# A change to a kernel

A Trainium2 kernel in raw Bass. Each change is traced through the code before it is run; then its result is given, and at the end why.

## The inputs

From the reference program:

~~~python
D_MODEL = 1024
BATCH = 1
SEQ = 512
DEPTH = 2
D_FF = 2816
D_MIX = D_MODEL
HEAD_DIM = 64
N_HEADS = 8
N_KV_HEADS = 2
GROUP = N_HEADS // N_KV_HEADS
ATTN_W = N_HEADS * HEAD_DIM
KV_W = N_KV_HEADS * HEAD_DIM
CONV_CH = D_MIX - ATTN_W
CONV_WIDTH = 31
WINDOW = 128
BLOCK = 128
ROT_DIM = HEAD_DIM // 4
ROPE_THETA = 500000.0
PLE_DIM = 256
EPS = 1e-6
IN_W = ATTN_W + 2 * KV_W + 2 * CONV_CH
SPLITS = (ATTN_W, ATTN_W + KV_W, ATTN_W + 2 * KV_W, ATTN_W + 2 * KV_W + CONV_CH)
N_GDN = 6
N_NSA = 6
N_NSA_KV = 2
NSA_REP = N_NSA // N_NSA_KV
N_SB = 4
D_GDN = N_GDN * HEAD_DIM
D_NSA = N_NSA * HEAD_DIM
D_NSA_KV = N_NSA_KV * HEAD_DIM
D_SB = N_SB * HEAD_DIM
D_MIX_2 = D_GDN + D_NSA + D_SB
GDN_CONV = 4
GDN_CHUNK = 64
CMP_LEN = 32
CMP_STRIDE = 16
CMP_HIDDEN = 128
SEL_BLOCK = 64
SEL_TOPK = 16
WINDOW_2 = 512
Q_BLOCK = 128
FFN_CONV = 3
D_PLE = 256
ROPE_THETA_2 = 10000.0
NEG = -1e30
FORCE_SCORE = 1e4
SPLIT_POINTS = tuple(int(c) for c in np.cumsum(SPLIT_SIZES)[:-1])
def setup_inputs(seed=0):
    out = dict(first_inputs(seed))
    for name, value in second_inputs(seed + 1).items():
        if name != "x":
            out[name + "_2"] = value
    return out
def setup_inputs(seed=0):
    import zlib
    import numpy as np
    out = dict(_drawn_inputs(seed))
    spreads = {}
    factors = {'ffn1_norm': 4.172,
     'attn_out_norm': 2.839,
     'conv_out_norm': 3.582,
     'ffn2_norm': 6.932,
     'ple_norm': 5.36,
     'ln_mix_2': 4.817,
     'gdn_norm_2': 24.156,
     'nsa_pe_k_2': 8.0,
     'nsa_norm_2': 64.0,
     'sb_norm_2': 64.0,
     'ln_ffn_2': 7.29,
     'ln_ple_2': 64.0,
     'ple_norm_2': 180.542,
     'ln_final_2': 167.247,
     'nsa_pe_v_2': 7.651}
    for name, (base, spread) in spreads.items():
        noise = np.random.default_rng([zlib.crc32(name.encode()), seed]).standard_normal(out[name].shape)
        drawn = base * np.exp(spread * noise) if base else spread * noise
        out[name] = jnp.asarray(drawn.astype(out[name].dtype))
    for name, factor in factors.items():
        out[name] = (out[name] * factor).astype(out[name].dtype)
    return out
~~~

## The kernel

This version passes the check below. Parts that the changes do not touch are left out, as marked.

~~~python
import itertools
from contextlib import ExitStack, contextmanager
import numpy as np
import concourse.bass as bass
from concourse import mybir
F32 = mybir.dt.float32
F32R = mybir.dt.float32r
I32 = mybir.dt.int32
ACT = mybir.ActivationFunctionType
ALU = mybir.AluOpType
AX_X = mybir.AxisListType.X
P = 128
T = 512
NB = T // P
D = 1024
DC = D // P
FF = 2816
FC = FF // P
HD = 64
DEPTH = 2
EPS = 1e-6
NEG = -1e30
# ... lines 23 to 28 stand in the diff
NCMP = 31
HN, HS = 6, 4
IN2 = ([("rows", 0), ("rope", 0), ("vc", 0), ("rope", 1), ("tok", 0), ("rope", 2), ("tok", 1)]
       + [("rope", 3 + n) for n in range(3)] + [("conv", n) for n in range(9)] + [("z", n) for n in range(3)]
       + [("sq", 0), ("sq", 1), ("sk", 0), ("sk", 1), ("tok", 2), ("tok", 3)])
CONV_AT = 10
ITEM_FROM = [0] * 15 + [4 * n for n in range(10)] + [39, 42, 45, 48]
U2_PLE = len(IN2)
U2_OUT = U2_PLE + 2
U2_FFN = U2_OUT + DC
U2_GATE = U2_FFN + FFN_UNITS
U2 = U2_GATE + DC
H1, KV1 = 8, 2
TAPS = 31
CT = 4
U1_IN = FFN_UNITS
U1_PLE = U1_IN + 14
U1_OUT = U1_PLE + 2
U1_FFN2 = U1_OUT + DC
U1_GATE = U1_FFN2 + FFN_UNITS
U1 = U1_GATE + DC
class Count:
    def __init__(self, **start):
        self.count = dict(start)
    def up(self, name):
        self.count[name] = self.count.get(name, 0) + 1
        return self.count[name]
    @contextmanager
    def turns(self, i, n, per_turn):
        base = {k: self.count.get(k, 0) for k in per_turn}
        for k, m in per_turn.items():
            self.count[k] = i * m + base[k]
        yield
        for k, m in per_turn.items():
            self.count[k] = base[k] + n * m
def due(value):
    return not isinstance(value, int) or value > 0
# ... lines 66 to 71 stand in the diff
        self.at += (size + 31) // 32 * 32
        assert self.at <= self.end, (name, self.at, self.end)
        return t
CONST = {}
CON_A = 2 * P + 1
def const_columns():
    q = np.arange(P)
    parts = {}
    parts["ident"] = np.eye(P)
    parts["eps"] = np.full((P, 1), EPS)
    parts["mean_d"] = np.full((P, P), 1.0 / D)
    parts["eps2"] = np.full((P, 1), EPS * EPS)
    parts["mean_eps"] = np.full((P, P), EPS / D)
    parts["mean_c"] = np.full((P, P), 1.0 / 512)
    causal = np.where(q[None, :] <= q[:, None], 0.0, NEG)
    parts["band"] = np.concatenate([np.where(q[None, :] > q[:, None], 0.0, NEG), causal], 1)
    r = q % HD
    partner = np.where(r < 8, q + 8, np.where(r < 16, q - 8, q))
    parts["swap1"] = (q[:, None] == partner[None, :]) * 1.0
    f = np.float32(500000.0) ** (-np.arange(0, 16, 2, dtype=np.float32) / np.float32(16))
    parts["freq1"] = np.where(r < 16, f[r % 8], 0.0)[:, None]
    parts["sign1"] = np.where(r < 8, -1.0, np.where(r < 16, 1.0, 0.0))[:, None]
    r2 = q % HD
    parts["swap2"] = (q[:, None] == np.where(r2 < 32, q + 32, q - 32)[None, :]) * 1.0
    f2 = np.float32(10000.0) ** (-np.arange(32, dtype=np.float32) / np.float32(32))
    parts["freq2"] = f2[r2 % 32][:, None]
    parts["sign2"] = np.where(r2 < 32, -1.0, 1.0)[:, None]
    parts["head_sum"] = (q[:, None] // HD == q[None, :] // HD) * 1.0
    parts["causal"] = np.concatenate([np.zeros((P, 3 * P)), causal], 1)
    parts["seen"] = np.where(q[:, None] <= q[None, :], 0.0, NEG)
    parts["pad1"] = np.zeros((P, -sum(v.shape[1] for v in parts.values()) % 8))
    parts["before"] = np.where(q[:, None] < q[None, :], 0.0, NEG)
    parts["neg_tri"] = np.where(q[:, None] >= q[None, :], -1.0, 0.0)
    parts["neg_one"] = np.full((P, P), -1.0)
    parts["pad"] = np.zeros((P, -sum(v.shape[1] for v in parts.values()) % 8))
    parts["pick"] = np.concatenate([np.repeat((q % 32 == h)[:, None] * 1.0, P, 1) for h in range(6)], 1)
    parts["pick2"] = np.concatenate([(q[:, None] % 32 == 2 * t + q[None, :] // HD) * 1.0 for t in range(3)], 1)
    for n in range(LEVELS + 1):
        s = 2 ** n
        parts[f"level{n}"] = ((q[:, None] // (2 * s) == q[None, :] // (2 * s)) & (q[:, None] // s % 2 == 0)
                              & (q[None, :] // s % 2 == 1)) * 1.0
    tok = q[:, None] + P * np.arange(NB)[None, :]
    parts["cmp_mask"] = np.where(16 * np.arange(32)[None, None, :] + 31 <= tok[:, :, None], 0.0, NEG).reshape(P, -1)
    parts["cmp_any"] = (tok >= 31) * 1.0
    at, cols = {}, 0
    for k, v in parts.items():
        at[k] = (cols, v.shape[1])
        cols += v.shape[1]
    return at, np.concatenate(list(parts.values()), 1).astype(np.float32)
SMALL1 = {}
_n = 0
for _k, _w in [("ffn1", 8), ("mix", 8), ("ffn2", 8), ("ple", 8), ("ln_g", 4), ("ln_b", 4), ("conv_b", 4),
               ("conv_out", 4), ("taps", 4 * TAPS), ("sinks", 8), ("attn_out", 512)]:
    SMALL1[_k] = (_n, _w)
    _n += _w
NS1 = _n
SMALL2 = {}
_n = 0
for _k, _w in [("mix", 8), ("ffn", 8), ("gate", 8), ("ple", 8), ("conv", 36), ("fconv", 132), ("a_log", 1), ("dt", 1),
               ("head_norm", 8), ("pe_k", 16), ("pe_v", 16), ("w2_k", 64),
               ("w2_v", 64)]:
    SMALL2[_k] = (_n, _w)
    _n += _w
NS2 = _n
def build(nc, io, which):
    with ExitStack() as ctx:
        base = -(-nc.sbuf_base // 64) * 64
        room = nc.sbuf_bytes_remaining
        ctx.enter_context(nc.sbuf_tensor("arena", [P, room // 4 - 48], F32))
        sb = Layout(nc, base, room - 256)
# ... lines 142 to 157 stand in the diff
        rstd = sb("rstd", [P, T])
        gbuf_at = sb.at
        gbuf = sb("gbuf", [P, T])
        ubuf = sb("ubuf", [P, T])
        sbuf = sb("sbuf", [P, T])
        fbuf = sb("fbuf", [P, T])
        sq = sb("sq", [P, 2, T])
        e_at = sb.at
        e_t = sb("e_t", [P, DC, T])
        gfin = sb("gfin", [P, 24])
        mix_at = sb.at
        small1 = Layout(nc, mix_at, sb.end - mix_at)("small1", [P, NS1])
        small2 = Layout(nc, mix_at, sb.end - mix_at)("small2", [P, NS2])
        acc1 = Layout(nc, f_at, 4096)("acc1", [P, T])
        acc2 = Layout(nc, f_at + 2048, 2048)("acc2", [P, T])
        def c(name):
            a, n = at[name]
            return con[:, a:a + n]
        ps = [ctx.enter_context(nc.psum_tensor(f"ps{k}", [P, 512], F32)) for k in range(8)]
        DB, STAT, BK = ps[0:2], ps[2], ps[3:8]
        FLOW = ["raw0", "raw1", "raw2", "raw3", "w_hi", "w_lo", "unit", "bank"]
        flow = {n: ctx.enter_context(nc.semaphore(n)) for n in FLOW}
        blocks = {0: ((1, 0), (1, 1), (2, 0), (2, 1)), 1: ((1, 0), (1, 1)), 2: ((2, 0), (2, 1))}[which]
        at_unit = list(itertools.accumulate([0] + [(U1, U2)[b - 1] for b, _ in blocks]))
        def stream(i):
            return io[f"w{blocks[i][0]}"][blocks[i][1]]
        def start_block(first, sems):
            with ExitStack() as own:
                s = {n: own.enter_context(nc.semaphore(n)) for n in ["start_in", "start_dve", "start_act"]}
                ids = [v.num for v in s.values()]
                tb = Layout(nc, f_at, 32768)
                pre = "a" if first else "b"
                posi = tb(f"posi{pre}", [P, T], I32)
                ang, turn, red = tb(f"ang{pre}", [P, T]), tb(f"turn{pre}", [P, T]), tb(f"red{pre}", [P, T])
                k = "1" if first else "2"
                with nc.Block() as block:
                    @block.sync
                    def _(sp):
                        n = 2
                        sp.dma_start(posi[:, :], io["pos" + k]).then_inc(s["start_in"], 16)
                        sp.dma_start(con[:, :], io["consts"]).then_inc(s["start_in"], 16)
                        if first or which == 2:
                            sp.dma_start(h[:, :, :], io["x"]).then_inc(s["start_in"], 16)
                            n = 3
                        sp.wait_ge(s["start_in"], 16 * n)
                    @block.vector
                    def _(dve):
                        st = Count()
                        v = nc.vector
                        dve.wait_ge(s["start_in"], 48 if (first or which == 2) else 32)
                        v.tensor_copy(turn[:, :], posi[:, :]).then_inc(s["start_dve"], 1)
                        dve.wait_ge(s["start_dve"], st.up("start_dve"))
                        v.tensor_scalar(ang[:, :], turn[:, :], c("freq" + k), None, ALU.mult)\
                            .then_inc(s["start_dve"], 1)
                        dve.wait_ge(s["start_dve"], st.up("start_dve"))
                        two_pi = 2 * np.pi
                        c1 = 6.28125
                        c2 = float(np.float32(np.round((two_pi - c1) * 2.0 ** 20) / 2.0 ** 20))
                        c3 = two_pi - c1 - c2
                        magic = 1.5 * 2.0 ** 23
                        for out, quarter in ((sin, 0.0), (cos, 0.25)):
                            v.tensor_scalar(turn[:, :], ang[:, :], 1 / two_pi, quarter, ALU.mult, ALU.add)\
# ... lines 220 to 256 left out
        def final_norm(gain, out):
            with ExitStack() as own:
                s = {n: own.enter_context(nc.semaphore(n)) for n in ["gain_in", "fin_sq", "fin_sum", "fin_dve", "fin_out"]}
                ids = [v.num for v in s.values()]
                gcol = Layout(nc, f_at, 32768)("gcol" + gain, [P, DC])
# ... lines 262 to 318 left out
        def act_split(act, s, st, i, k):
# ... lines 320 to 322 left out
            nc.scalar.activation(wh[k % 2][:, :], raw[k % 4][:, :], ACT.Copy).then_inc(s["w_hi"], 1)
        def dve_split(dve, s, st, i, k):
            dve.wait_ge(s["w_hi"], i * 4 + (k + 1))
            nc.vector.tensor_tensor(wl[k % 2][:, :], raw[k % 4][:, :], wh[k % 2][:, :].bitcast(F32),
                                    ALU.subtract).then_inc(s["w_lo"], 1)
        def pe_unit(pe, s, i, k, hi, lo, n=DC, chunk_waits=None, stat=None, order=None):
# ... lines 329 to 332 left out
            for at_, q in enumerate(order):
# ... lines 334 to 336 left out
                a, b = wh[k % 2][:, q * P:(q + 1) * P], wl[k % 2][:, q * P:(q + 1) * P]
                nc.tensor.matmul(DB[k % 2][:, :], a, hi(q), start=(q == order[0]), stop=False)
                nc.tensor.matmul(DB[k % 2][:, :], a, lo(q), start=False, stop=False)
                last = nc.tensor.matmul(DB[k % 2][:, :], b, hi(q), start=False, stop=(q == order[-1]))
# ... lines 341 to 343 left out
        def pe_chunks(k, hi, lo, chunks, start, stop):
            for n, q in enumerate(chunks):
                a, b = wh[k % 2][:, q * P:(q + 1) * P], wl[k % 2][:, q * P:(q + 1) * P]
                nc.tensor.matmul(DB[k % 2][:, :], a, hi(q), start=start and n == 0, stop=False)
                nc.tensor.matmul(DB[k % 2][:, :], a, lo(q), start=False, stop=False)
                last = nc.tensor.matmul(DB[k % 2][:, :], b, hi(q), start=False, stop=stop and n == len(chunks) - 1)
            return last
        def x_hi(q):
            return xh[:, q, :]
        def x_lo(q):
            return xl[:, q, :]
        def f_hi(q):
            return fh[:, q, :]
        def f_lo(q):
            return fl[:, q, :]
        def act_tile(act, s, st, j, gain, n, dst=xh):
# ... lines 360 to 386 left out
        def dve_tile(dve, s, st, j, gain, n, hi=xh, lo=xl):
            dve.wait_ge(s["x_hi"], n + 1)
            scale = 1.0 if isinstance(gain, str) else gain[:, j:j + 1]
            nc.vector.scalar_tensor_tensor(lo[:, j, :], h[:, j, :], scale,
                                           hi[:, j, :].bitcast(F32), ALU.mult, ALU.subtract).then_inc(s["x_lo"], 1)
# ... lines 392 to 439 left out
        def act_ffn(act, s, st, base, ff_before, gain, x_n, sq_n, pair_body, stat_n, sums=0, dst=xh, trig=False):
# ... lines 441 to 459 left out
        def dve_ffn(dve, s, st, base, ff_before, gain, x_n, factor, pair_body, stat_n, hi=xh, lo=xl, trig=None):
            for g, n, u, pair in ffn_units(base):
# ... lines 462 to 467 left out
                for j in range(DC):
# ... lines 469 to 474 left out
                    if g == len(GROUPS) - 1 and gain is not None:
                        dve.wait_ge(s["bank"], k + 1)
                        dve_tile(dve, s, st, j, gain, x_n + j, hi, lo)
                    if g == 1 and trig:
                        dve_trig(dve, s, st, j, trig)
        tl = Layout(nc, mix_at + 4096, 8192)
# ... lines 481 to 488 left out
        def dve_trig(dve, s, st, j, k):
            v = nc.vector
            two_pi = 2 * np.pi
            c1 = 6.28125
            c2 = float(np.float32(np.round((two_pi - c1) * 2.0 ** 20) / 2.0 ** 20))
            c3 = two_pi - c1 - c2
            magic = 1.5 * 2.0 ** 23
            out, quarter = ((sin, 0.0), (cos, 0.25))[j >= 4]
            def done(ins):
                ins.then_inc(s["trig"], 1)
                dve.wait_ge(s["trig"], st.up("trig"))
            if j == 0:
                dve.wait_ge(s["pos_in"], 16)
                done(v.tensor_copy(turn[:, :], posi[:, :]))
                done(v.tensor_scalar(ang[:, :], turn[:, :], c("freq" + k), None, ALU.mult))
            if j in (1, 4):
                done(v.tensor_scalar(turn[:, :], ang[:, :], 1 / two_pi, quarter, ALU.mult, ALU.add))
                done(v.tensor_scalar(turn[:, :], turn[:, :], magic, None, ALU.add))
                done(v.tensor_scalar(turn[:, :], turn[:, :], -magic, None, ALU.add))
            if j in (2, 5):
                done(v.scalar_tensor_tensor(red[:, :], turn[:, :], -c1, ang[:, :], ALU.mult, ALU.add))
                done(v.scalar_tensor_tensor(red[:, :], turn[:, :], -c2, red[:, :], ALU.mult, ALU.add))
                done(v.scalar_tensor_tensor(red[:, :], turn[:, :], -c3, red[:, :], ALU.mult, ALU.add))
            if j in (3, 6):
                done(v.tensor_scalar(red[:, :], red[:, :], quarter * two_pi, 3.1415925, ALU.add, ALU.min))
                done(v.tensor_scalar(out[:, :], red[:, :], -3.1415925, None, ALU.max))
            if j == 7:
                dve.wait_ge(s["trig_sin"], 1)
                done(v.tensor_scalar(sin[:, :], sin[:, :], c("sign" + k), None, ALU.mult))
        def act_swiglu(act, s, st, i, k, chunk, n, g8, size):
            act_split(act, s, st, i, k + 2)
            act.wait_ge(s["bank"], i * 4 + (k + 1))
            nc.scalar.activation(sbuf[:, :], gbuf[:, :], ACT.Silu).then_inc(s["silu"], 1)
            act_split(act, s, st, i, k + 3)
            act.wait_ge(s["ff"], n + 1)
            nc.scalar.activation(fh[:, chunk, :], fbuf[:, :], ACT.Copy).then_inc(s["ff_hi"], 1)
        def dve_swiglu(dve, s, st, i, k, chunk, n, g8, size):
            v = nc.vector
            dve.wait_ge(s["unit"], i * 4 + (k + 1))
            v.tensor_tensor(gbuf[:, :], DB[k % 2][:, :], rstd[:, :], ALU.mult).then_inc(s["bank"], 1)
            dve_split(dve, s, st, i, k + 2)
            dve.wait_ge(s["unit"], i * 4 + (k + 2))
            v.tensor_tensor(ubuf[:, :], DB[(k + 1) % 2][:, :], rstd[:, :], ALU.mult).then_inc(s["bank"], 1)
            dve.wait_ge(s["silu"], n + 1)
            dve.wait_ge(s["bank"], i * 4 + (k + 2))
            v.tensor_tensor(fbuf[:, :], ubuf[:, :], sbuf[:, :], ALU.mult).then_inc(s["ff"], 1)
            dve_split(dve, s, st, i, k + 3)
            dve.wait_ge(s["ff_hi"], n + 1)
            v.tensor_tensor(fl[:, chunk, :], fbuf[:, :], fh[:, chunk, :].bitcast(F32), ALU.subtract)\
                .then_inc(s["ff_lo"], 1)
        def block1():
            names = COMMON + ["rot_mm", "rot_done", "v_mm", "v_tok", "conv_in", "prod", "pool_add", "conv_dve",
                              "diag", "tap", "gate", "p_in", "p_hi", "p_lo", "ple_mm", "ple_ev", "s_mm",
                              "max_ready", "prob", "pt_mm", "pt_ready", "pv_mm",
                              "sink_in", "sink_exp", "o_ready", "o_sum", "o_root", "o_normed",
                              "o_mm", "attn_hi", "attn_lo", "mean_mm", "y_ready", "xc_ready", "xc_sq", "var_mm",
                              "ln_root", "ln_ready", "conv_act", "conv_sq", "cn_mm", "cn_root", "conv_normed",
                              "conv_hi", "conv_lo", "sig", "out_done", "e_sq", "e_add", "e_mm"]
            with ExitStack() as own:
                s = {n: own.enter_context(nc.semaphore(n)) for n in names}
                ids = [v.num for v in s.values()]
                s.update(flow)
# ... lines 551 to 558 stand in the diff
                v_tok = m("v_tok", [P, NB, P])
                upad = m("upad", [P, CT, TAPS - 1 + T])
                y = m("y", [P, CT, T])
                tap_out = m("tap_out", [P, 3, T])
                rstd_e = m("rstd_e", [P, T])
                a = Layout(nc, x_at, 32768)
                sm = a("sm", [P, 3, 2, 2 * P])
                prob = a("prob", [P, 2, 2, 2 * P])
                pt = a("pt", [P, 2, 2, 2 * P])
                o_tok = a("o_tok", [P, NB, 512])
                PAIRS = NB * H1 // 2
                negm = a("negm", [P, 32])
                den = a("den", [P, 32])
                es = a("es", [P, NB, 2, H1])
                negsink = a("negsink", [P, H1])
                ss = a("ss", [P, 2, NB])
                o_sq = gbuf
                ln_sq = (sq[:, 0, :], sq[:, 1, :], ubuf[:, :], fbuf[:, :])
                POOL_CT, DVE_CT, PE_CT = (0, 2), 1, 3
                N_PROD = len(POOL_CT) * TAPS
                f = Layout(nc, f_at, 32768)
                p_t = f("p_t", [P, 2, T])
                p_hi = f("p_hi", [P, 2, T], F32R)
                p_lo = f("p_lo", [P, 2, T], F32R)
                diag = f("diag", [P, TAPS, P])
                e_part = (tap_out[:, 0, :], tap_out[:, 1, :])
                e_sum = tap_out[:, 2, :]
                PLE_AT = 7
                SILU_AT = 11
                TAIL = (BK[4], BK[3], BK[0], BK[1])
                def g(name):
                    o, n = SMALL1[name]
                    return small[:, o:o + n]
                def ple_mm(n):
                    return ("unit", o + U1_PLE + n // 4 + 1) if n % 4 == 3 else ("ple_mm", n + 1 - n // 4)
                def ple_read(n):
                    return ("bank", o + U1_PLE + n // 4 + 1) if n % 4 == 3 else ("ple_ev", n + 1 - n // 4)
                taps = g("taps").rearrange("p (c j) -> p c j", c=CT)
                for layer in range(DEPTH):
                    i_block = blocks.index((1, layer))
                    o, first = at_unit[i_block], i_block == 0
                    after = blocks[i_block + 1] if i_block + 1 < len(blocks) else None
                    made = DC * first
                    with nc.Block() as block:
                        @block.sync
                        def _(sp):
                            if first:
                                sp.dma_start(raw[0][:, :], stream(0)[0]).then_inc(s["raw0"], 16)
                                for q in range(4):
                                    sp.dma_start(h[:, 2 * q:2 * q + 2, :], io["x"][:, 2 * q:2 * q + 2])\
                                        .then_inc(s[f"h_in{q}"], 16)
                                    if q == 0:
                                        sp.dma_start(con[:, 0:CON_A], io["consts"][:, 0:CON_A]).then_inc(s["con_a"], 16)
                                for u in range(1, 4):
                                    sp.dma_start(raw[u][:, :], stream(0)[u]).then_inc(s[f"raw{u}"], 16)
                                sp.dma_start(con[:, CON_A:], io["consts"][:, CON_A:]).then_inc(s["con_in"], 16)
                                sp.dma_start(gfin[:, 0:8], io["final1"]).then_inc(s["con_in"], 16)
                                if which == 0:
                                    sp.dma_start(gfin[:, 8:16], io["final2"]).then_inc(s["con_in"], 16)
                                sp.dma_start(posi[:, :], io["pos1"]).then_inc(s["pos_in"], 16)
                            sp_weights(sp, s, i_block)
                        @block.gpsimd
# ... lines 621 to 655 left out
                        def _(pe):
# ... lines 657 to 680 left out
                            def ple(n):
# ... lines 682 to 689 left out
                                for q in range(2):
                                    col = (n % 4 * 2 + q) * P
                                    w_h, w_l = wh[u % 2][:, col:col + P], wl[u % 2][:, col:col + P]
# ... lines 693 to 696 left out
                            def scores(m):
                                b, lo = m // 4, max(m // 4 - 1, 0) * P
# ... lines 699 to 702 left out
                                for e in range(2):
                                    hd = m % 4 * 2 + e
                                    rows = slice(hd // 4 * HD, hd // 4 * HD + HD)
                                    last = mm(BK[m % 2][:, e * 256:e * 256 + (b + 1) * P - lo],
                                              q_t[rows, hd % 4, b * P:(b + 1) * P],
                                              k_t[rows, lo:(b + 1) * P], start=True, stop=True)
# ... lines 709 to 804 left out
                            for n in range(DC):
                                pe_unit(pe, s, 0, o + U1_GATE + n, lambda q: gh[:, q, :], lambda q: gl[:, q, :], DC,
# ... lines 807 to 824 left out
                        def _(act):
# ... lines 826 to 938 left out
                            act_ffn(act, s, st, o + U1_FFN2, FC, "plain", made + 16, None, act_swiglu, 3,
                                    dst=gh, trig=after == (2, 0))
# ... lines 941 to 967 left out
                        def _(dve):
# ... lines 969 to 1088 left out
                            def attn_lo(b):
                                dve.wait_ge(s["attn_hi"], b + 1)
                                cols = slice(b * P, (b + 1) * P)
                                v.tensor_tensor(fl[:, 0:4, cols],
# ... lines 1093 to 1145 left out
                            for q in range(CT):
                                dve.wait_ge(s["conv_hi"], q + 1)
                                v.tensor_tensor(fl[:, 4 + q, :], y[:, q, :], fh[:, 4 + q, :].bitcast(F32),
# ... lines 1149 to 1155 left out
                            attn_lo(2)
                            dve_split(dve, s, st, 0, o + U1_OUT + 1)
                            attn_lo(3)
                            for n in range(DC):
                                u = o + U1_OUT + n
                                dve.wait_ge(s["unit"], u + 1)
                                v.tensor_tensor(h[:, n, :], DB[u % 2][:, :], h[:, n, :], ALU.add)\
                                    .then_inc(s["bank"], 1)
                                if n < DC - 1:
                                    dve_split(dve, s, st, 0, u + 2)
                                dve.wait_ge(s["bank"], u + 1)
                                dve_tile(dve, s, st, n, g("ffn2"), made + 8 + n)
                                if n == 0:
                                    dve.wait_ge(s["stat_read"], 3)
                                    v.reciprocal(rstd_e[:, :], rstd_e[:, :]).then_inc(s["dve_step"], 1)
                                    dve.wait_ge(s["dve_step"], st.up("dve_step"))
                                v.scalar_tensor_tensor(e_t[:, n, :], e_t[:, n, :], g("ple")[:, n:n + 1],
                                                       rstd_e[:, :], ALU.mult, ALU.mult).then_inc(s["dve_step"], 1)
                                st.up("dve_step")
                            dve_ffn(dve, s, st, o + U1_FFN2, FC, "plain", made + 16, 0.5, dve_swiglu, 4, gh, gl,
                                    "2" if after == (2, 0) else None)
                            gain = g("ffn1") if after == (1, 1) else gfin[:, 16:24]
                            dve_split(dve, s, st, 0, o + U1_GATE + 1)
                            for n in range(DC):
                                u = o + U1_GATE + n
                                if n == 0 and after == (2, 0):
                                    dve.wait_ge(s["small_in"], 16 * first + 16)
                                    v.tensor_tensor(gain, gfin[:, 0:8], small2[:, 0:8], ALU.mult).then_inc(s["gain"], 1)
                                    dve.wait_ge(s["gain"], st.up("gain"))
                                dve.wait_ge(s["sig"], n + 1)
                                v.tensor_tensor(gbuf[:, :], sbuf[:, :], e_t[:, n, :], ALU.mult).then_inc(s["bank"], 1)
                                dve.wait_ge(s["bank"], u + 1)
                                v.tensor_tensor(h[:, n, :], h[:, n, :], gbuf[:, :], ALU.add)\
                                    .then_inc(s["out_done"], 1)
                                if n < DC - 2 or n == DC - 2 and after:
                                    dve_split(dve, s, st, 0, u + 2)
                                if n and after:
                                    dve_tile(dve, s, st, n - 1, gain, made + 24 + n - 1)
                            if after:
                                dve_tile(dve, s, st, DC - 1, gain, made + 24 + DC - 1)
                    nc.gpsimd.sem_clear(range(min(ids), max(ids) + 1))
                    nc.all_engine_barrier()
        def block2():
            names = COMMON + ["tap0", "conv_done", "z_ready", "post_mm", "post_done", "p_in", "p_hi", "p_lo",
                              "ple_mm", "ple_ev", "sig", "out_done", "gate_conv",
                              "l2_mm", "l2_root", "l2_done", "l2_sq", "sp_a", "g_rows", "g_exp",
                              "rows_mm", "row_hi", "row_lo", "picks", "ident_r", "tok_ready", "tok_exp", "last_exp", "kb_ready",
                              "pre_mm", "pre_read", "dec", "low0", "tri0", "eg_ready", "qg_ready",
                              "b_ready", "u_mm", "u_ready", "v_mm", "inv_ready", "tt_mm", "tri_ready", "tri_turned",
                              "uw_mm", "uw_ready", "vn_mm", "vn_ready", "os_mm", "s_state", "o_copy",
                              "z_mm", "z_abs", "z_ln", "z_sp", "e_mm", "e_exp", "sbo_mm", "sb_done",
                              "w1_in", "dup_in", "dup_ready",
                              "hid_zero", "hid_mm", "hid", "cmp_mm", "cmp_kv", "cs_mm", "cs_sub",
                              "cs_exp", "ct_mm", "ct_ready", "co_mm", "co_out", "s_mm",
                              "max_ready", "prob", "pt_mm", "pt_ready", "pv_mm", "o_out",
                              "nsa_done", "hn_sq", "hn_red", "hn_root", "hn_done",
                              "o_mm", "mix_gate", "mix_hi", "mix_lo"]
            with ExitStack() as own:
                s = {n: own.enter_context(nc.semaphore(n)) for n in names}
                ids = [v.num for v in s.values()]
                s.update(flow)
# ... lines 1217 to 1224 stand in the diff
                sk_t = m("sk_t", [P, 2, T])
                tok_at = m.at
                tok = m("tok", [P, 4, NB, P])
                rows_t = m("rows_t", [P, T])
                rows_k = m("rows_k", [P, NB, P])
                o_all = Layout(nc, e_at, 16384)("o_all", [P, NB, D])
                cbuf = m("cbuf", [P, 2, T + 3])
                ybuf = m("ybuf", [P, T])
                f = Layout(nc, f_at, 32768)
                qkv = f("qkv", [P, 9, T])
                roped = f("roped", [P, 6, T])
                vc_t = f("vc_t", [P, T])
                pick_r = Layout(nc, con_at + 4 * at["pick"][0], 9 * 4 * P)("pick_r", [P, 9 * P], F32R)
                rows_s = Layout(nc, f.at - 2048, 2048)("rows_s", [P, T], F32R)
                p_t = Layout(nc, small_end + 6144, 4096)("p_t2", [P, 2, T])
                def g(name):
                    o, n = SMALL2[name]
                    return small[:, o:o + n]
                gtaps = g("conv").rearrange("p (c j) -> p c j", c=9)
                ftaps = g("fconv").rearrange("p (c j) -> p c j", j=3)
                L2_FROM = 19
                posted = [n for n, (kind, _) in enumerate(IN2) if kind in ("rope", "tok")]
                def ple_mm(n):
                    return ("unit", o + U2_PLE + n // 4 + 1) if n % 4 == 3 else ("ple_mm", n + 1 - n // 4)
                def ple_read(n):
                    return ("bank", o + U2_PLE + n // 4 + 1) if n % 4 == 3 else ("ple_ev", n + 1 - n // 4)
                def act_conv_pair(act, s, st, i, k, chunk, n, g8, size):
                    w = chunk * 2 + 2 * g8
                    def first_tap(half):
                        act.wait_ge(s["bank"], i * 4 + (k + half + 1))
                        nc.scalar.activation((ybuf, ubuf)[half][:, :], cbuf[:, half, 3:], ACT.Copy,
                                             scale=ftaps[:, w + half, 2:3]).then_inc(s["tap0"], 1)
                    def silu():
                        act.wait_ge(s["gate_conv"], n + 1)
                        nc.scalar.activation(sbuf[:, :], ybuf[:, :], ACT.Silu).then_inc(s["silu"], 1)
                    act_split(act, s, st, i, k + 2)
                    first_tap(0)
                    if chunk + 1 < size:
                        act_split(act, s, st, i, k + 3)
                        first_tap(1)
                        silu()
                    else:
                        silu()
                        first_tap(1)
                        act_split(act, s, st, i, k + 3)
                    act.wait_ge(s["ff"], n + 1)
                    nc.scalar.activation(fh[:, chunk, :], fbuf[:, :], ACT.Copy).then_inc(s["ff_hi"], 1)
                def dve_conv_pair(dve, s, st, i, k, chunk, n, g8, size):
                    v = nc.vector
                    w = chunk * 2 + 2 * g8
                    def remainder(chunk, n):
                        dve.wait_ge(s["ff_hi"], n + 1)
                        v.tensor_tensor(fl[:, chunk, :], fbuf[:, :], fh[:, chunk, :].bitcast(F32), ALU.subtract)\
                            .then_inc(s["ff_lo"], 1)
                    def read(half):
                        dve.wait_ge(s["unit"], i * 4 + (k + half + 1))
                        v.tensor_tensor(cbuf[:, half, 3:], DB[(k + half) % 2][:, :], rstd[:, :], ALU.mult)\
                            .then_inc(s["bank"], 1)
                    def later_taps(half):
                        out, sem = ((ybuf, "gate_conv"), (ubuf, "dve_step"))[half]
                        dve.wait_ge(s["tap0"], n * 2 + 10 + half)
# ... lines 1286 to 1306 left out
                a = Layout(nc, x_at, 32768)
                hd2 = lambda layout_, name: [layout_(f"{name}{n}", [P, NB, P]) for n in range(2)]
                a_at = a.at
# ... lines 1310 to 1312 left out
                p_l = Layout(nc, a_at, 8192)
                p_hi = p_l("p_hi2", [P, 2, T], F32R)
                p_lo = p_l("p_lo2", [P, 2, T], F32R)
                tri_t = [hd2(a, "tri_t"), hd2(Layout(nc, tok_at, 4096), "tri_u")]
                b2_ = Layout(nc, gbuf_at, 12288)
# ... lines 1318 to 1361 left out
                def act_picks(act, s):
                    x, y = at["pick"][0], at["pick2"][0] + 3 * P
# ... lines 1364 to 1432 left out
                cl = Layout(nc, f_at + 18432, 14336)
                sp_b = cl("sp_b", [P, 1280])
                before_r = Layout(nc, con_at + 4 * at["before"][0], 4 * P)("before_r", [P, P], F32R)
# ... lines 1436 to 1457 left out
                def picked(name, n, r):
                    first_col = at[name][0] - at["pick"][0] + n * P
# ... lines 1460 to 1690 left out
                def pe_sb(pe, s, phase):
                    hd, k = divmod(phase, 4)
# ... lines 1693 to 1702 left out
                def act_sb(act, s, st, phase):
                    A = nc.scalar.activation
                    hd, k = divmod(phase, 4)
# ... lines 1706 to 1715 left out
                def act_sb_late(act, s, st, phase):
                    hd, k = divmod(phase, 4)
# ... lines 1718 to 1721 left out
                def dve_sb(dve, s, st, phase):
                    hd, k = divmod(phase, 4)
# ... lines 1724 to 1729 left out
                def dve_sb_late(dve, s, st, phase):
                    hd, k = divmod(phase, 4)
# ... lines 1732 to 1751 left out
                dup_l = Layout(nc, small_end, 14336)
                dup = [dup_l(f"dup_{n}", [P, 2, T]) for n in "kv"]
                tok_l = Layout(nc, tok_at + 4096, 4096)
                xab = [[l(f"x{'ab'[i]}{k}", [P, 2, 32, 8]) for i in range(2)] for k, l in enumerate((dup_l, tok_l))]
                w1k, w1v = (Layout(nc, f_at + 8192 * k, 8192)(f"w1{'kv'[k]}", [P, 16, P]) for k in range(2))
                small_n = m("small_n", [P, 192])
                ring_at = m.at
# ... lines 1759 to 1763 left out
                ring = Layout(nc, ring_at, 8192)
                az = ring("az", [P, 1280])
                o_sq = ring("o_sq", [P, NB, P])
                ident_r = Layout(nc, ring_at + 8192, 512)("ident_r", [P, P], F32R)
                assert ring_at + 8192 + 512 <= m.end
                dl = Layout(nc, ring_at, 8192)
# ... lines 1770 to 2047 left out
                def dve_lo(dve, s, st, p_):
                    q = HEADS[p_]
                    dve.wait_ge(s["mix_hi"], p_ + 1)
                    if q < GT:
                        nc.vector.tensor_tensor(fl[:, q, :], gated(q), fh[:, q, :].bitcast(F32), ALU.subtract)\
                            .then_inc(s["mix_lo"], 1)
                    else:
                        nc.vector.scalar_tensor_tensor(fl[:, q, :], H_BANK[p_ % 3][:, :], g("head_norm")[:, q:q + 1],
                                                       fh[:, q, :].bitcast(F32), ALU.mult, ALU.subtract)\
                            .then_inc(s["mix_lo"], 1)
                def pe_ple(pe, s, n):
# ... lines 2059 to 2066 left out
                    for q in range(2):
                        col = (n % 4 * 2 + q) * P
                        w_h, w_l = wh[u % 2][:, col:col + P], wl[u % 2][:, col:col + P]
# ... lines 2070 to 2266 left out
                for layer in range(DEPTH):
# ... lines 2268 to 2272 left out
                    with nc.Block() as block:
# ... lines 2274 to 2297 left out
                        def _(pe):
# ... lines 2299 to 2373 left out
                            for n in range(DC):
                                pe_unit(pe, s, 0, o + U2_GATE + n, lambda q: gh[:, q, :], lambda q: gl[:, q, :], DC,
# ... lines 2376 to 2380 left out
                        def _(act):
# ... lines 2382 to 2472 left out
                            act_ffn(act, s, st, o + U2_FFN, 0, g("gate"), made + 8, made + 16, act_conv_pair, 3,
                                    3, gh)
# ... lines 2475 to 2499 left out
                        def _(dve):
# ... lines 2501 to 2648 left out
                            dve_ffn(dve, s, st, o + U2_FFN, 0, g("gate"), made + 8, 1.0, dve_conv_pair, 3, gh, gl)
# ... lines 2650 to 2688 left out
def ffn_stream(gate_up, down):
    gu, parts, at = tiles(gate_up), [], 0
    for n in GROUPS:
        for j in range(at, at + n):
            parts += [gu[:, j:j + 1], gu[:, FC + j:FC + j + 1]]
        d = tiles(down[:, at * P:(at + n) * P])
        parts.append(np.pad(d, ((0, 0), (0, 0), (0, 0), (0, UW - n * P))))
        at += n
    return parts
def ple_stream(w):
    t = tiles(w)
    L = t.shape[0]
    return [t.reshape(L, 2, 4, P, 2 * P).transpose(0, 1, 3, 2, 4).reshape(L, 2, P, UW)]
def cols(v):
    return v.reshape(v.shape[0], -1, P).transpose(0, 2, 1)
def rows(v):
    return np.broadcast_to(v[:, None, :], (v.shape[0], P, v.shape[1]))
def layout(i, which):
    i = {k: np.asarray(v) for k, v in i.items()}
    a = {"consts": const_columns()[1]}
    a["x"] = i["x"][0].T.reshape(DC, P, T).transpose(1, 0, 2)
    if which in (0, 1):
        w = i["w_in"]
        qw = w[:, :, :512].reshape(DEPTH, D, 2, 4, HD).transpose(0, 1, 3, 2, 4).reshape(DEPTH, D, 512)
        k, v = w[:, :, 512:640], w[:, :, 640:768]
        ca, cg = tiles(w[:, :, 768:1280]), tiles(w[:, :, 1280:1792])
        conv = np.stack([cg, ca], 2).reshape(DEPTH, 8, P, UW)
        a["w1"] = np.concatenate(
            ffn_stream(i["ffn1_w_gate_up"], i["ffn1_w_down"]) + [conv, tiles(k), tiles(v), tiles(qw)]
            + ple_stream(i["w_ple"]) + [tiles(i["w_out"])] + ffn_stream(i["ffn2_w_gate_up"], i["ffn2_w_down"])
            + [tiles(i["w_ple_gate"])], 1)
        taps = i["conv_w"].transpose(0, 2, 1).reshape(DEPTH, CT, P, TAPS).transpose(0, 2, 1, 3).reshape(DEPTH, P, -1)
        a["small1"] = np.concatenate(
            [cols(i[n]) for n in ("ffn1_norm", "mix_norm", "ffn2_norm", "ple_norm", "conv_ln_g", "conv_ln_b",
                                  "conv_b", "conv_out_norm")]
            + [taps, rows(i["sinks"]), rows(i["attn_out_norm"])], 2)
        a["p1"] = i["p"][:, 0].transpose(0, 2, 1).reshape(DEPTH, 2, P, T).transpose(0, 2, 1, 3)
        a["pos1"] = np.broadcast_to(i["positions"], (P, T))
        a["final1"] = cols(i["final_norm"][None])[0]
    if which in (0, 2):
        w = i["w_in_2"]
        edges = np.cumsum([0, 384, 384, 384, 384, 6, 6, 384] + [128] * 6 + [18, 256, 256, 256])
        part = [w[:, :, x:y] for x, y in zip(edges[:-1], edges[1:])]
        gq, gk, gv, gz, ga, gb, nq, kc, vc, ks, vs, kw, vw, gate, sq, sk, sv = part
        rows_w = np.zeros((DEPTH, D, P), w.dtype)
        rows_w[:, :, 0:6], rows_w[:, :, 64:70], rows_w[:, :, 32:50] = ga, gb, gate
        nq = nq.reshape(DEPTH, D, 2, 3, HD).transpose(0, 1, 3, 2, 4).reshape(DEPTH, D, 384)
        a["w2"] = np.concatenate(
            [tiles(x) for x in (rows_w, kc, vc, ks, vs, kw, vw, nq, gq, gk, gv, gz, sq, sk, sv)]
            + ple_stream(i["w_ple_2"]) + [tiles(i["w_out_2"])] + ffn_stream(i["w_up_2"], i["w_down_2"])
            + [tiles(i["w_ple_gate_2"])], 1)
        conv = i["gdn_conv_2"].transpose(0, 2, 1).reshape(DEPTH, 9, P, 4).transpose(0, 2, 1, 3).reshape(DEPTH, P, 36)
        fc = i["ffn_conv_2"].transpose(0, 2, 1).reshape(DEPTH, 2, FC, P, 3).transpose(0, 3, 2, 1, 4)
        head = lambda v: np.pad(v, ((0, 0), (0, P - 6)))[:, :, None]
        head_norm = np.stack([np.tile(i[n], (1, 2)) for n in 3 * ["gdn_norm_2"] + 3 * ["nsa_norm_2"] + 2 * ["sb_norm_2"]],
                             2)
        pe = lambda v: v.reshape(DEPTH, 16, 2, HD).transpose(0, 2, 3, 1).reshape(DEPTH, P, 16)
        a["small2"] = np.concatenate(
            [cols(i[n]) for n in ("ln_mix_2", "ln_ffn_2", "ln_ple_2", "ple_norm_2")]
            + [conv, fc.reshape(DEPTH, P, 132), head(i["gdn_a_log_2"]), head(i["gdn_dt_bias_2"]),
               head_norm, pe(i["nsa_pe_k_2"]),
               pe(i["nsa_pe_v_2"]), i["nsa_cmp_k_w2_2"], i["nsa_cmp_v_w2_2"]], 2)
        a["w1c"] = np.stack([i[n].reshape(DEPTH, 16, P, P).transpose(0, 2, 1, 3)
                             for n in ("nsa_cmp_k_w1_2", "nsa_cmp_v_w1_2")], 1)
        a["p2"] = i["p_2"][:, 0].transpose(0, 2, 1).reshape(DEPTH, 2, P, T).transpose(0, 2, 1, 3)
        a["pos2"] = np.broadcast_to(i["positions_2"], (P, T))
        a["final2"] = cols(i["ln_final_2"][None])[0]
    return {k: np.ascontiguousarray(v) for k, v in a.items()}
WHICH = 0
# ... lines 2758 to 2764 stand in the diff
    io["out"] = nc.dram_tensor("out_0", (P, DC, T), F32, kind="ExternalOutput").ap()
    build(nc, io, WHICH)
    r = _run(nc, [arrays], core_ids=[0])
    got = r.results[0]["out_0"]
    return got.transpose(2, 1, 0).reshape(1, T, D)
~~~

## The check

Each version is built for the chip and then run in the instruction-level simulator with its race detector on. The run must end, and the outputs must be finite and agree with the reference within bounds. A version can fail by a data race, a semaphore race, a deadlock, NaN or inf, wrong values, a read of memory that it has not written, or a refusal by the build. The simulator fills memory that was never written with NaN and refuses most reads of bytes that still belong to an earlier tile. The race detector takes semaphore waits and drains, with what follows from them, as order. Queue order serves between TensorE's matmuls and transposes, except in the row-tile case below; on another engine it does not order a compute instruction's write after an earlier compute instruction's read, whatever the distance. It also counts as data races, when nothing orders them, two engines on one PSUM bank and 32-partition quadrant, reads included; two matmuls from different row tiles of one tiling mode into one bank and quadrant; and two Pool instructions in which different Q7 cores both read or both write the same 16 partitions, the cores being counted from each operand's start partition. A wait on an engine's compute instruction covers its earlier compute instructions. Most reads of SBUF or PSUM bytes last written under another tensor's name are refused, padding included.

## Change 1, to the kernel above

~~~diff
--- before.py
+++ after.py
@@ -23,6 +23,7 @@
 GROUPS = [8, 8, FC - 16]
 AHEAD = 3
 UW = DC * P
+LINE = 512
 FFN_UNITS = sum(2 * g + DC for g in GROUPS)
 GT = 3
 LEVELS = 6
@@ -66,6 +67,9 @@
 class Layout:
     def __init__(self, nc, start, size):
         self.nc, self.at, self.end = nc, start, start + size
+    def phase(self, offset):
+        self.at += (offset - self.at) % LINE
+        return self
     def __call__(self, name, shape, dt=F32):
         size = 4 * int(np.prod(shape[1:]))
         t = self.nc.alloc_sbuf_tensor_at(name, shape, dt, offset=self.at)
@@ -142,16 +146,17 @@
         at, table = const_columns()
         NCONST = table.shape[1]
         h = sb("h", [P, DC, T])
-        x_at = sb.at
-        xh = sb("xh", [P, DC, T], F32R)
-        xl = sb("xl", [P, DC, T], F32R)
-        f_at = sb.at
+        x_at = sb.phase(128).at
+        xh = sb.phase(128)("xh", [P, DC, T], F32R)
+        xl = sb.phase(160)("xl", [P, DC, T], F32R)
+        f_at = sb.phase(256).at
         fh = sb("fh", [P, 8, T], F32R)
-        fl = sb("fl", [P, 8, T], F32R)
+        fl = sb.phase(320)("fl", [P, 8, T], F32R)
+        sb.phase(128)
         raw = [sb(f"raw{k}", [P, UW]) for k in range(4)]
-        wh = [sb(f"wh{k}", [P, UW], F32R) for k in range(2)]
-        wl = [sb(f"wl{k}", [P, UW], F32R) for k in range(2)]
-        con_at = sb.at
+        wh = [sb.phase((128, 448)[k])(f"wh{k}", [P, UW], F32R) for k in range(2)]
+        wl = [sb.phase((144, 384)[k])(f"wl{k}", [P, UW], F32R) for k in range(2)]
+        con_at = sb.phase(128).at
         con = sb("con", [P, NCONST])
         cos = sb("cos", [P, T])
         sin = sb("sin", [P, T])
@@ -551,8 +556,8 @@
                 m = Layout(nc, mix_at, sb.end - mix_at)
                 small = small1
                 m.at += -(-4 * NS1 // 32) * 32
-                gl_ = Layout(nc, m.at, 32768)
-                gh, gl = (gl_(f"gate1{n}", [P, DC, T], F32R) for n in ("hi", "lo"))
+                gl_ = Layout(nc, m.at, 34816)
+                gh, gl = (gl_.phase(k)(f"gate1{n}", [P, DC, T], F32R) for n, k in (("hi", 32), ("lo", 416)))
                 q_t = m("q_t", [P, 4, T])
                 k_t = m("k_t", [P, T])
                 v_t = m("v_t", [P, T])
@@ -1217,8 +1222,8 @@
                 m = Layout(nc, mix_at, sb.end - mix_at)
                 small = small2
                 m.at += -(-4 * NS2 // 32) * 32
-                gl_ = Layout(nc, m.at, 32768)
-                gh, gl = (gl_(f"gate2{n}", [P, DC, T], F32R) for n in ("hi", "lo"))
+                gl_ = Layout(nc, m.at, 34816)
+                gh, gl = (gl_.phase(k)(f"gate2{n}", [P, DC, T], F32R) for n, k in (("hi", 136), ("lo", 288)))
                 small_end = m.at
                 z_t = m("z_t", [P, 3, T])
                 sq_t = m("sq_t", [P, 2, T])
@@ -2758,7 +2763,7 @@
 def kernel(**inputs):
     import concourse.bacc as _bacc
     from concourse.bass_utils import run_bass_kernel_spmd as _run
-    nc = _bacc.Bacc("TRN2", target_bir_lowering=False, num_devices=1)
+    nc = _bacc.Bacc("TRN2", target_bir_lowering=False, num_devices=1, dynamic_dma_scratch_size=4096)
     arrays = {"in_" + k: v for k, v in layout(inputs, WHICH).items()}
     io = {k[3:]: nc.dram_tensor(k, v.shape, mybir.dt.from_np(v.dtype), kind="ExternalInput").ap()
           for k, v in arrays.items()}
~~~

### Trace

1. Hunks in order.
 - `LINE = 512` is a new constant.
 - `Layout.phase` moves `self.at` up to the next address that is `offset` modulo 512 and returns the layout.
 - The `build` hunk moves `xh`, `xl`, `fh`, `fl`, `raw`, `wh`, `wl`, `con`, and with them everything placed after.
 - The block1 and block2 hunks move `gate1hi/lo` and `gate2hi/lo` to phases 32, 416 and 136, 288, in a layout of 34816 bytes.
 - The `Bacc` call sets `dynamic_dma_scratch_size=4096`.
 No semaphore, wait, PSUM bank or instruction changes.

2. `phase` arithmetic. `(offset - self.at) % LINE` is never negative in Python, so `at` only moves up, by at most 511. No two tiles of one layout can be made to overlap by it. In the list comprehensions each `sb.phase(...)("wh{k}")` runs in turn, so wh0, wh1, wl0, wl1 keep their order. The generator over `("hi", 32), ("lo", 416)` unpacks to gh then gl.

3. Space in `sb`. Every moved tile ahead of con has a size that is a multiple of 512 (16384 or 4096), so residues carry over.
 - Before xh: at most 511. xl: 128 to 160 adds 32. f_at: 160 to 256 adds 96. fl: 256 to 320 adds 64.
 - raw: 320 to 128 adds 320. wh0 adds 0. wh1: 128 to 448 adds 320. wl0: 448 to 144 adds 208. wl1: 144 to 384 adds 240. con: 384 to 128 adds 256.
 The sum is at most 511 + 1536 = 2047 bytes. If the scratch was the 16 KiB that the Trainium skill's page on SBUF gives as the carveout, 12288 bytes are released. The pads are smaller than that, and `assert ring_at + 8192 + 512 <= m.end` gains room.

4. Anchors kept as numbers. Does any anchor differ from its tile? `x_at = sb.phase(128).at`, and the following `sb.phase(128)` adds 0, so xh starts at x_at. f_at is fh's start, because fh is placed with no further phase. con_at is con's start. `before_r` and `pick_r` use con_at plus a column offset, so they still lie on the constants they replace. gbuf_at and its 12288 bytes still cover gbuf, ubuf, sbuf, fbuf and sq (4 × 2048 + 4096), with no phase between them. e_at is unchanged in kind.

5. Overlays at x_at. The region was 32768 bytes and now spans 32768 + 32 + 96 = 32896 to f_at. `a = Layout(nc, x_at, 32768)` ends before f_at, and its own assert holds it to 32768. `p_l` lies within the first 8192 bytes, all inside xh. No spill into fh.

6. Overlays at f_at. fh covers 0 to 16384, fl covers 16448 to 32832, and raw comes later. Layouts of 32768 from f_at stay below raw. acc1 and acc2 lie in fh[0..1] as before. Block2's qkv is 18432, roped 12288 and vc_t 2048, total 32768, and cl runs from 18432 for 14336, also ending at 32768. Bounds hold.

7. Does the 64-byte shift of fl create a new pair? In block1 `diag` is 15872 bytes from 12288 to 28160, in slots of 512. `fl[:, 0:4]` formerly covered 16384 to 24576, slots 8 to 23. It now covers 16448 to 24640, slots 8 to 24, so slot 24 is new. `attn_lo(2)` and `attn_lo(3)` are coded after the `conv_lo` loop, whose `y` comes from the finished convolution. The placing of `attn_lo(0)` and `(1)` is left out. Only a wait ending exactly between taps 23 and 24 would expose slot 24, and nothing printed shows one.

8. Same question in block2. fl[0] now ends at 18496 and covers the first 64 bytes of `sp_b` at 18432. `dve_lo` waits `mix_hi` at `p_ + 1`, after a head's mixed output exists. The last reads of sp_b are left out. The neighbouring fl slots already lay over sp_b in the passing version, so the phases of mixing and of these temporaries had to be ordered there, but the precise edge cannot be read. A small risk remains. All of fl that PE reads is written under fl's name by `dve_lo` or the FFN remainder before use, so the shift itself gives no foreign-name read.

9. The same for xl, shifted 32 bytes. In block1 o_tok occupies 14336 to 22528 of `a`, over xh[7] and xl[0..2]. `dve_tile(..., made + 8 + n)` writes x tiles only after `unit` for an output-projection unit, which follows all attention results. A slot boundary 32 bytes later falls in the same dead region.

10. Gate tiles in block1. NS1 = 32 + 16 + 124 + 8 + 512 = 692 columns, 2768 bytes, so m.at is mix_at + 2784. gh starts at most 511 later, gl 16384 + 384 after it, ending at most 33663 bytes past m.at, under 34816. Relative to m.at: q_t to 8192, k_t 10240, v_t 12288, v_tok 14336, upad 23008, y 31200, tap_out 37344, rstd_e 39392. The new tail reaches at most tap_out's first two parts, which are `e_part`. Are those live? e_t is scaled by rstd_e in the output projection, before `dve_ffn` writes gl in its last group, so the PLE sums are over. rstd_e at 37344 is not reached. The trig tiles at mix_at + 4096 to 12288 already lay under gh. They are used at `g == 1`, while gh is written at `g == len(GROUPS) - 1`, which closes it. small2 needs 1480 bytes and ends before gh.

11. Gate tiles in block2. NS2 = 370 columns, 1480 bytes, so m.at is mix_at + 1504. Past small_end: z_t to 6144, sq_t 10240, sk_t 14336, tok 22528, rows_t 24576, rows_k 26624, cbuf 30752, ybuf 32800, state 33312, tiny 34464, small_n 35232. cbuf and ybuf are live in this FFN. Can an earlier gl slot now hit them too soon? gl[0] is written only after the last group's down unit, and that unit needs every `ff_lo` of the group. The last pair's `ff` needs `silu` from ybuf, and both taps from cbuf. DVE also waits `ff_hi` after its read of ybuf's product. So every cbuf and ybuf read precedes any gl write by semaphore, whichever slot covers them.

12. The tail of gl. hi at 136 and lo at 288 differ by 152, so gl ends at most 33431 past small_end, over state and at most the start of tiny, short of small_n at 34464 and of ring_at at 35232. state and tiny belong to the phase before the output projection, though their uses are left out. ident_r starts 8192 past ring_at and is untouched. The next layer begins after a barrier as block1's tail prints.

13. Alignment. Phases 136 and 144 are multiples of 8 and 16, not of 32. Operands are 4-byte F32R or F32, and the Trainium skill's SBUF page requires only a multiple of the element size for an operand start. Later `at` values: con at 128 restores 32-byte alignment for all following tiles. gh and gl use their own layout, so m is not disturbed.

14. Scratch of 4096. The Trainium skill's page on DMA says SWDGE rings live in this carveout and HWDGE has none. All printed DMAs are `sp.dma_start`. The gpsimd body is left out; its visible work is the pool taps. Nothing shown needs the ring.

15. Forecast. The riskiest new accesses are the 64 bytes by which fl meets diag slot 24 and sp_b, and gl's tail over ybuf's end and state. The down-unit wait closes cbuf and ybuf, and the output-projection order closes tap_out. Synchronisation and values are otherwise unchanged, space grows in the kernel's favour, and a pass is expected, with a residue for an unseen boundary race.

Verdict before the run: it passes the check (chance of passing: 86 in 100).

### Result

The version was refused by the build.

~~~text
AssertionError: SBUF tensor wl0_60 offset=111760 not aligned to 32
  line 2771, in kernel: build(nc, io, WHICH)
  line 158, in build: wl = [sb.phase((144, 384)[k])(f"wl{k}", [P, UW], F32R) for k in range(2)]
  line 75, in __call__: t = self.nc.alloc_sbuf_tensor_at(name, shape, dt, offset=self.at)
~~~

## Trying a fix

The build refuses `wl0` at byte 111760, because `alloc_sbuf_tensor_at` wants a multiple of 32: 111760 = 3492 × 32 + 16. It is also 218 × 512 + 144, the residue that the change's `(144, 384)[k]` asks of `phase` for k = 0. Step 13 met 144 and 136 but judged them by element size alone, while the allocator asks for 32 bytes. `gate2hi` has the same slip: its phase 136 leaves 8 modulo 32 and would be refused later. All other phases (32, 128, 160, 256, 288, 320, 384, 416, 448) are multiples of 32. The repair must give these two tiles legal residues. Changing the two numbers keeps the staggering; rounding inside `phase` would hide what is asked. `wl0` takes 160, distinct from `wh0`'s 128, and `gate2hi` takes 128.

~~~diff
--- before.py
+++ after.py
@@ -156,5 +156,5 @@
         raw = [sb(f"raw{k}", [P, UW]) for k in range(4)]
         wh = [sb.phase((128, 448)[k])(f"wh{k}", [P, UW], F32R) for k in range(2)]
-        wl = [sb.phase((144, 384)[k])(f"wl{k}", [P, UW], F32R) for k in range(2)]
+        wl = [sb.phase((160, 384)[k])(f"wl{k}", [P, UW], F32R) for k in range(2)]
         con_at = sb.phase(128).at
         con = sb("con", [P, NCONST])
@@ -1224,5 +1224,5 @@
                 m.at += -(-4 * NS2 // 32) * 32
                 gl_ = Layout(nc, m.at, 34816)
-                gh, gl = (gl_.phase(k)(f"gate2{n}", [P, DC, T], F32R) for n, k in (("hi", 136), ("lo", 288)))
+                gh, gl = (gl_.phase(k)(f"gate2{n}", [P, DC, T], F32R) for n, k in (("hi", 128), ("lo", 288)))
                 small_end = m.at
                 z_t = m("z_t", [P, 3, T])
~~~

Every phase is now a multiple of 32. Around `wl0` the pads become 224 + 224 instead of 208 + 240, so the total of 448 and `con_at` stay. `gate2lo` ends at most 511 + 16384 + 160 + 16384 = 33439 bytes past `small_end`, below 34816 and `ring_at` at 35232. The refusal came before any run, so a race at the shifted overlays, or a left-out use of the smaller scratch, may still show; both look unlikely. Chance of passing: 84 in 100.

The patched version passed the check.

The run confirms that both starts are now accepted and that the moved tiles bring no race or wrong value in the check; the patched version was not run on a chip. The patch cures the placement fault and adds no order. It gives up two requested residues: `wl0` now shares 160 with `xl`, and `gate2hi` shares 128 with `xh`. No run tested the `gate2hi` hunk alone, so its refusal is computed, not seen.

## Why change 1 failed

As this kernel calls `alloc_sbuf_tensor_at`, a tensor must start at a multiple of 32 bytes; the build's assertion states this rule. Before the change the printed layouts kept it by themselves: `build` rounds its base to 64, `__call__` rounds every size to 32, and the small tiles are stepped over in multiples of 32. `phase` sets a start after that rounding and does nothing to restore it, so the residue it is given has to be legal itself.

On a chip. The build refuses this version, so no program exists and nothing reaches a chip.

The trace in hindsight. Step 13 went wrong. It noted "Phases 136 and 144 are multiples of 8 and 16, not of 32" and then closed on the element-size rule for an operand start. That rule governs an access; the allocator's rule for a tensor's base is separate and was assumed away. The printed code hinted at it: `m.at += -(-4 * NS1 // 32) * 32` rounds by hand past the small tiles, work that 4-byte alignment would not need.

Step 13's remark that con at 128 restores alignment missed that `wl0` itself must be placed first.

Step 7's ranges hold: `fl[:, 0:4]` from 16448 to 24640 reaches 64 bytes into slot 24, and it no longer covers the first 64 bytes of slot 8. The patched version keeps that overlap and passed.

Step 10's bound holds too: phases 32 and 416 leave a 384-byte gap between the gate tiles, so the end is at most 511 + 32768 + 384 = 33663.

To carry over. When a change sets the start address of tensors placed by `alloc_sbuf_tensor_at`, check each new offset modulo 32, apart from the element-size rule for operands. Rounding to 32 in the surrounding layout code is a hint that the allocator may demand it.
